# A change to a kernel

A Trainium2 kernel in raw Bass. Each change is traced through the code before it is run; then its result is given, and at the end why.

## The inputs

From the reference program:

~~~python
D_MODEL = 1024
BATCH = 1
SEQ = 512
DEPTH = 1
CHUNK = 64
CONV_CH = 512
CONV_WIDTH = 31
HG_HEADS = 4
HG_DK = 128
HG_DV = 128
HG_WIDTH = HG_HEADS * HG_DK
SB_HEADS = 8
SB_DH = 64
SB_WIDTH = SB_HEADS * SB_DH
N_BRANCH = 3
D_FF = 4 * D_MODEL
QBLK = 128
EPS = 1e-6
IN_SIZES = (CONV_CH, CONV_CH, HG_WIDTH, HG_WIDTH, HG_HEADS * HG_DV, HG_HEADS * HG_DV,
            SB_WIDTH, SB_WIDTH, SB_WIDTH, N_BRANCH * D_MODEL)
D_IN = int(sum(IN_SIZES))
SPLIT_IDX = [int(v) for v in np.cumsum(IN_SIZES)[:-1]]
_first_inputs = first_inputs
_narrow_inputs = first_inputs
DEPTH_2 = 2
N_HEADS = 8
HEAD_DIM = 128
D_ATTN = N_HEADS * HEAD_DIM
Q_BLOCK = 128
FORGET_BIAS = 2.0
D_RNN = D_MODEL
N_RNN_BLOCKS = 16
RNN_BLOCK = D_RNN // N_RNN_BLOCKS
CONV_WIDTH_2 = 4
LRU_C = 8.0
D_FF_2 = 2816
NORM_EPS = 1e-6
N_IN = 3 * D_ATTN + N_HEADS + 2 * D_RNN + 2 * D_MODEL
_drawn_inputs = setup_inputs
def setup_inputs(seed=0):
    out = dict(first_inputs(seed))
    for name, value in second_inputs(seed + 1).items():
        if name != "x":
            out[name + "_2"] = value
    return out
def setup_inputs(seed=0):
    import zlib
    import numpy as np
    out = dict(_drawn_inputs(seed))
    spreads = {}
    factors = {'gate_b': 4.997,
     'conv_ln_b': 3.172,
     'sb_qn_g': 4.384,
     'sb_kn_g': 3.059,
     'ffn1_norm_2': 4.953,
     'mix_norm_2': 4.656,
     'q_norm_2': 8.0,
     'k_norm_2': 8.0,
     'conv_b_2': 2.959,
     'lru_b_a_2': 8.0,
     'lru_b_x_2': 8.0,
     'ffn2_norm_2': 5.709}
    for name, (base, spread) in spreads.items():
        noise = np.random.default_rng([zlib.crc32(name.encode()), seed]).standard_normal(out[name].shape)
        drawn = base * np.exp(spread * noise) if base else spread * noise
        out[name] = __import__('jax').numpy.asarray(drawn.astype(out[name].dtype))
    for name, factor in factors.items():
        out[name] = (out[name] * factor).astype(out[name].dtype)
    return out
~~~

## The kernel

This version passes the check below. Parts that the changes do not touch are left out, as marked.

~~~python
from contextlib import ExitStack, contextmanager
import concourse.bass as bass
from concourse import mybir
F32 = mybir.dt.float32
F32R = mybir.dt.float32r
I8 = mybir.dt.int8
ALU = mybir.AluOpType
ACT = mybir.ActivationFunctionType
AX_X = mybir.AxisListType.X
P = 128
S = 512
D = 1024
KT = D // P
TT = S // P
RING = 3
# ... lines 16 to 18 left out
MOD_RING = 8
# ... lines 20 to 38 left out
TOK = S // 2
# ... lines 40 to 72 left out
        self.ring = 2
        self.shift = 0
    def at(self, more=0):
        value = self.n + more
        for register, per in self.turns:
            value = register * per + value
        return value
    def widen(self):
        self.ring, self.shift = WIDE, (2 - self.n) % WIDE
# ... lines 82 to 91 left out
        self.aux = Count()
# ... lines 93 to 129 left out
        self.rounded = Count()
        self.rt = Count()
        self.sc = Count()
        self.scaled = Count()
        self.scan = Count()
        self.spl = Count()
        self.sums = Count()
        self.squares = Count()
        self.singles = Count()
        self.sq = Count()
# ... lines 140 to 153 left out
                      self.rounded, "rt": self.rt, "sc": self.sc, "scaled": self.scaled, "scan": self.scan, "spl": self.spl, "singles": self.singles, "sq": self.sq, "split": self.split, "sums": self.sums, "squares": self.squares, "t": self.t, "tiles": self.tiles, "turn":
# ... lines 155 to 157 left out
    before = {k: v.n for k, v in counts.named.items()}
# ... lines 159 to 168 left out
def need(eng, sem, value):
    if not isinstance(value, int) or value > 0:
        eng.wait_ge(sem, value)
def build(nc, x_t, c_row, par1, par2, lru, forget, mod_w, first, stream, cum_rows, out_t):
    with ExitStack() as ctx:
        def sb(name, shape, dt=F32):
            return ctx.enter_context(nc.sbuf_tensor(name, shape, dt))
        def sem(name):
            return ctx.enter_context(nc.semaphore(name))
        ps = ctx.enter_context(nc.psum_tensor("ps", [P, 8, S], F32))
        raw = sb("raw", [P, RING, D])
        w_hi = sb("w_hi", [P, RING, D], F32R)
        w_lo = sb("w_lo", [P, RING, D], F32R)
        a_hi, a_lo = sb("a_hi", [P, KT, S], F32R), sb("a_lo", [P, KT, S], F32R)
        b_hi, b_lo = sb("b_hi", [P, KT, S], F32R), sb("b_lo", [P, KT, S], F32R)
        xres = sb("xres", [P, KT, S])
        params = sb("params", [P, max(N_PAR1, N_PAR2)])
        cols = sb("cols", [P, 128])
# ... lines 187 to 191 left out
        before = sb("before", [P, P])
# ... lines 193 to 195 left out
        sgate = sb("sgate", [P, 2, S])
# ... lines 197 to 221 left out
        modp = cols[:, 8:56]
        scale1 = cols[:, 56:64]
        scale2 = cols[:, 64:72]
        keep = cols[:, 72:76]
        q_col = cols[:, 76:77]
        eps_col = cols[:, 77:78]
# ... lines 228 to 233 left out
        ones_p = ones[:, 0:P]
        N0 = ARENA - BRANCH - 4 * S
        rt, tt, sq_sum = area(N0, S), area(N0 + S, 2, S), area(N0 + 3 * S, S)
# ... lines 237 to 307 left out
        x_turns = [gate_s23, up_s23, both_s4, area(2 * S, D)]
        neg_cum_f = row_tile[0:HEADS, :]
        f_row, f_abs, f_quads = probs[0:HEADS, 0, :], probs[0:HEADS, 1, :], probs[:, 1, :]
        c_loaded, par_loaded, x_loaded, lru_loaded, out_stored = sem("c_loaded"), sem("par_loaded"), sem("x_loaded"), sem("lru_loaded"), sem("out_stored")
        x_part_loaded = [sem(f"x_part_loaded{i}") for i in range(4)]
        first_loaded = [sem(f"first_loaded{k}") for k in range(KT)]
        masks_ready, c_spread = sem("masks_ready"), sem("c_spread")
        even_squares, pair_squares, first_summed, first_rt, x_scaled, first_ready = (
            sem("even_squares"), sem("pair_squares"), sem("first_summed"), sem("first_rt"), sem("x_scaled"), sem("first_ready"))
        mod_loaded = [sem(f"mod_loaded{i}") for i in range(MOD_RING)]
        late_loaded = [sem(f"late_loaded{i}") for i in range(2)]
        raw_loaded = [sem(f"raw_loaded{i}") for i in range(RING)]
        mod_used, mod_ready, c_ready, consts_ready = sem("mod_used"), sem("mod_ready"), sem("c_ready"), sem("consts_ready")
        hi_ready, lo_ready = sem("hi_ready"), sem("lo_ready")
        tiles_done, act_evacuated, dve_evacuated, aux_evacuated = (
            sem("tiles_done"), sem("act_evacuated"), sem("dve_evacuated"), sem("aux_evacuated"))
        tile_scaled = sem("tile_scaled")
        sq_ready, x_sq_ready, x_sq_added = sem("sq_ready"), sem("x_sq_ready"), sem("x_sq_added")
        square_full, square_split = sem("square_full"), sem("square_split")
        stat_done, rt_ready, normalised = sem("stat_done"), sem("rt_ready"), sem("normalised")
        t_ready, op_rounded, op_ready, hidden_ready = sem("t_ready"), sem("op_rounded"), sem("op_ready"), sem("hidden_ready")
        conv_ready, mean_done, centred = sem("conv_ready"), sem("mean_done"), sem("centred")
        gelu_ready, lru_scanned = sem("gelu_ready"), sem("lru_scanned")
        keep_asked, keep_ready, log_asked, log_ready = sem("keep_asked"), sem("keep_ready"), sem("log_asked"), sem("log_ready")
        decay_asked, decay_ready, level_ready, level_done, level_merged, head_done = (
            sem("decay_asked"), sem("decay_ready"), sem("level_ready"), sem("level_done"), sem("level_merged"), sem("head_done"))
        z_done, z_read, log1p_ready, sp_ready, arg_done, diag_ready, a_ready, sigmoid_ready = (
            sem("z_done"), sem("z_read"), sem("log1p_ready"), sem("sp_ready"), sem("arg_done"), sem("diag_ready"), sem("a_ready"),
            sem("sigmoid_ready"))
        spl_logged, spl_ready = (
            sem("spl_logged"), sem("spl_ready"))
        f_asked, f_logged, cum_ready, cum_stored, cum_spread = (
            sem("f_asked"), sem("f_logged"), sem("cum_ready"), sem("cum_stored"), sem("cum_spread"))
        gates_done, lru_ready, root_asked, root_ready = sem("gates_done"), sem("lru_ready"), sem("root_asked"), sem("root_ready")
        halves_turned = sem("halves_turned")
        forget_loaded = sem("forget_loaded")
        fast_loaded = [sem(f"fast_loaded{j}") for j in range(6)]
# ... lines 345 to 350 stand in the diff
        first_copied = sem("first_copied")
        xn_ready, xn_rounded, turns_made, turns_rounded, turns_ready = (
            sem("xn_ready"), sem("xn_rounded"), sem("turns_made"), sem("turns_rounded"), sem("turns_ready"))
        scores_done, max_ready, exp_ready, probs_ready, turned, turned_copied = (
            sem("scores_done"), sem("max_ready"), sem("exp_ready"), sem("probs_ready"), sem("turned"), sem("turned_copied"))
        ENDS = [sum(SEGMENTS[:k + 1]) for k in range(PARTS + 1)]
        def fast_raw(part):
# ... lines 358 to 360 left out
        mlp_s23, mlp_s4 = gate_s23, both_s4[:, 0:S]
        def fast_units(part):
            if part == 0:
                w1, w2, d1, d2 = mlp_raw
                return [w1, w2, mlp_s23, mlp_s4, d1, d2]
            g1, g2, u1, u2, d1, d2 = fast_raw(part)
            return [g1, g2, gate_s23, u1, u2, up_s23, both_s4, d1, d2]
# ... lines 368 to 373 stand in the diff
        @block.sync
        def _(sp):
            def load_x(i):
                sp.dma_start(xres[:, 2 * i:2 * i + 2, :], x_t[:, 2 * i:2 * i + 2, :]).then_inc(x_part_loaded[i], 16)
            sp.dma_start(c_line, c_row).then_inc(c_loaded, 16)
            load_x(0)
            load_x(1)
# ... lines 381 to 389 left out
            for n in range(MOD_FIRST):
                load_mod(n)
                if n % 2:
                    sp.dma_start(first_w[:, n // 2, :], first[n // 2]).then_inc(first_loaded[n // 2], 16)
# ... lines 394 to 418 left out
            def load_groups(part, to, loaded, units):
# ... lines 420 to 428 left out
                with sp.Fori(1, TRIPS[part]) as i:
                    for j, unit in enumerate(units):
                        sp.wait_ge(fast_lo, i * LOWS[part] + (LOWERED[part] - LOWS[part] + unit + 1))
# ... lines 432 to 441 left out
            for m in range(KT):
                sp.wait_ge(dve_evacuated, V_TILES - KT + m + 1)
# ... lines 444 to 448 left out
        def _(pool):
# ... lines 450 to 547 left out
        def _(pe):
            c = Counts()
            def mm3(out, hi, lo, x_hi, x_lo, start, stop):
                pe.matmul(out, lo, x_hi, start=start, stop=False)
                pe.matmul(out, hi, x_lo, start=False, stop=False)
                return pe.matmul(out, hi, x_hi, start=False, stop=stop)
            def unit():
                pe.wait_ge(lo_ready, c.units.at(1))
                c.units.n += 1
                return (c.units.n - 1) % RING
            def bank_a():
                need(pe, act_evacuated, c.act.at(-1))
                c.act.n += 1
                return (c.act.n - 1) % 2
            def bank_v():
                need(pe, dve_evacuated, c.dve.at(1 - c.dve.ring))
                c.dve.n += 1
                return 2 + (c.dve.n - 1 + c.dve.shift) % c.dve.ring
            def tile(last):
                last.then_inc(tiles_done, 1)
                c.tiles.n += 1
            OF_A, OF_B = (a_hi, a_lo), (b_hi, b_lo)
            def project(bank, between=None, of=OF_A):
                s = unit()
                x_hi, x_lo = of
                for k in range(KT):
                    if between and k == KT // 2:
                        between()
                    w = slice(k * P, k * P + P)
                    last = mm3(ps[:, bank, :], w_hi[:, s, w], w_lo[:, s, w], x_hi[:, k, :], x_lo[:, k, :], k == 0, k == KT - 1)
                tile(last)
            def project_fresh(*banks, of=OF_A):
                slots = [unit() for _ in banks]
                x_hi, x_lo = of
                for k in range(KT):
                    pe.wait_ge(op_ready, c.op.at(k + 1))
                    w = slice(k * P, k * P + P)
                    last = [mm3(ps[:, bank, :], w_hi[:, s, w], w_lo[:, s, w], x_hi[:, k, :], x_lo[:, k, :], k == 0, k == KT - 1)
                            for s, bank in zip(slots, banks)]
                c.op.n += KT
                for made in last:
                    tile(made)
            def project_merged():
                x_hi, x_lo = OF_A
                slots, banks, last = [], [], [None, None]
# ... lines 593 to 641 left out
            def x_stats():
                need(pe, rt_ready, c.rt.at(0))
                need(pe, aux_evacuated, c.aux.at(0))
                need(pe, lru_scanned, c.scan.at(-1))
                pe.wait_ge(x_sq_added, c.sums.at(KT - 2))
                pe.matmul(ps[:, 7, :], ones_p, sq_sum, start=True, stop=False).then_inc(stat_done, 1)
                pe.wait_ge(x_sq_ready, c.squares.at(KT))
                pe.matmul(ps[:, 7, :], ones_p, tt[:, (KT - 1) % 2, :], start=False, stop=True).then_inc(stat_done, 1)
                c.sums.n += KT - 2
                c.squares.n += KT
                c.sq.n += 2
                c.rt.n += 1
# ... lines 654 to 812 left out
            def sb_pair(g, last_outs):
# ... lines 814 to 846 left out
                for m in range(4):
# ... lines 848 to 853 left out
                    project(bank_a(), beside_gate)
                    step(2 * m + 1)
                if g == 0:
                    pe.wait_ge(op_ready, c.op.at(0))
                def last_steps(m):
                    if g < 3:
                        step(8 + m)
                    elif m == 0:
# ... lines 862 to 864 left out
                if g == 3:
                    tile(outs(bank_a()))
                return outs
            pe.wait_ge(normalised, c.rt.at(0))
            pair_outs = None
            for g in range(4):
                pair_outs = sb_pair(g, pair_outs)
            c.dve.widen()
            for g in range(4):
# ... lines 874 to 889 stand in the diff
                s = (c.units.n + j) % RING
                for k in range(4):
                    w = slice(half * 4 * P + k * P, half * 4 * P + k * P + P)
                    x_hi, x_lo = operand(k)
                    last = mm3(out, w_hi[:, s, w], w_lo[:, s, w], x_hi, x_lo, k == 0, k == 3)
                last.then_inc(fast_done, 1)
            def turn(n):
                return lambda k: (t_hi[:, k, n, :], t_lo[:, k, n, :])
            t_1, t_3, t_4, t_2 = (turn(n) for n in range(4))
            def b_1a(k):
                return b_hi[:, k, 0:TOK], b_lo[:, k, 0:TOK]
            def b_2a(k):
                return b_hi[:, 4 + k, 0:TOK], b_lo[:, 4 + k, 0:TOK]
            def b_2b(k):
                return b_hi[:, 4 + k, TOK:S], b_lo[:, 4 + k, TOK:S]
            def mlp_chunk(first):
                left, right = slice(0, TOK), slice(TOK, S)
                x, z, y, w = UP_BANKS
                if first:
                    pe.wait_ge(act_evacuated, c.act.at(0))
                else:
                    pe.wait_ge(mlp_relu, c.relu.at(0))
                fast_product(ps[:, x, left], 0, 0, b_1a)
# ... lines 913 to 971 left out
            def fast_chunk(first):
                left, right = slice(0, TOK), slice(TOK, S)
# ... lines 974 to 1025 left out
            def lru_gates(pair):
# ... lines 1027 to 1037 left out
                def quarter(t, rows, turned):
                    cols = rows if not turned else low if rows == high else high
# ... lines 1040 to 1098 left out
            for layer in range(LAYERS):
# ... lines 1100 to 1121 left out
                for m in range(0, KT, 2):
                    if m:
                        gates()
                    else:
                        c.op.n += KT
                        pe.wait_ge(op_ready, c.op.at(0))
# ... lines 1128 to 1136 left out
                pe.wait_ge(op_ready, c.op.at(0))
                for m in range(KT):
                    project(bank_v(), of=OF_B)
# ... lines 1140 to 1142 left out
                pe.wait_ge(dve_evacuated, merged_tiles)
                for m in range(2, KT):
                    project(bank_v())
                ffn()
        @block.scalar
        def _(act):
            c = Counts()
            table = ["none"]
            def logs():
                if table[0] != "logs":
                    act.preload_act_table_set("natural_log_exp_and_others")
                    table[0] = "logs"
            def round_unit(slot, loaded):
                act.wait_ge(raw_loaded[slot], loaded)
                act.activation(w_hi[:, slot, :], raw[:, slot, :], ACT.Copy).then_inc(hi_ready, 1)
            def tick(ahead=0):
# ... lines 1159 to 1167 stand in the diff
                c.act.n += 1
            def evacuate_scaled(out, func, bias=0.0):
                act.wait_ge(tile_scaled, c.scaled.at(1))
                act.activation(out, ps[:, c.act.n % 2, :], func, bias=bias).then_inc(act_evacuated, 1)
                if func != ACT.Identity:
                    table[0] = "evicted"
                c.scaled.n += 1
                c.tiles.n += 1
                c.act.n += 1
            def pass_v(n=1):
                c.tiles.n += n
                c.dve.n += n
            def raw_hi(g, m, passed):
                act.wait_ge(dve_evacuated, c.dve.at(m + 1 - passed))
                act.activation(b_hi[:, m, :], xres[:, m, :], ACT.Identity, scale=par(PAR2, g, m)).then_inc(op_rounded, 1)
                c.op.n += 1
            def square(tile):
                need(act, stat_done, c.sq.at(-1))
                act.activation(spare_square(c.sq.n), tile, ACT.Square).then_inc(sq_ready, 1)
                c.sq.n += 1
            def full_square(tile):
                need(act, square_split, c.split.at(0))
                act.activation(sq_sum, tile, ACT.Square).then_inc(square_full, 1)
                c.split.n += 1
                c.sq.n += 1
            def inverse_rms(n, late=0, sign=1.0):
                logs()
                act.wait_ge(stat_done, c.sq.at(-late))
                need(act, normalised, c.rt.at(0))
                act.activation(rt, ps[:, 7, :], ACT.Ln, bias=eps_col, scale=sign / n)
                act.drain()
                act.activation(rt, rt, ACT.Exp, scale=-0.5).then_inc(rt_ready, 1)
                c.rt.n += 1
            def round_tiles(dst, ks, shift=None):
                need(act, tiles_done, c.tiles.at(0))
                for k in ks:
                    act.wait_ge(t_ready, c.t.at(1))
                    t = tt[:, c.t.n % 2, :]
                    if shift is None:
                        act.activation(dst[:, k, :], t, ACT.Copy).then_inc(op_rounded, 1)
                    else:
                        act.activation(dst[:, k, :], t, ACT.Identity, bias=shift[:, k:k + 1]).then_inc(op_rounded, 1)
                    c.t.n += 1
            def x_square(k):
                if k >= 2:
                    act.wait_ge(x_sq_added, c.sums.at(max(k - 2, 1)))
                act.activation(tt[:, k % 2, :], xres[:, k, :], ACT.Square).then_inc(x_sq_ready, 1)
                if k == KT - 1:
                    c.sums.n += KT - 2
            act.preload_act_table_set("silu_and_others")
            def first_square(k):
                act.wait_ge(x_part_loaded[k // 2], 16)
                act.activation(first_sq[:, k, :], xres[:, k, :], ACT.Square).then_inc(even_squares, 1)
# ... lines 1221 to 1227 left out
            act.activation(keep, keep, ACT.Exp).then_inc(keep_ready, 1)
# ... lines 1229 to 1232 left out
            act.activation(rt, rt, ACT.Exp, scale=-0.5).then_inc(first_rt, 1)
# ... lines 1234 to 1392 left out
            def sb_step(g, n):
# ... lines 1394 to 1398 left out
                if n < 8:
# ... lines 1400 to 1408 left out
                    act.activation(e, e, ACT.Ln, bias=one_col).then_inc(log1p_ready, 1)
                    c.z.n += 1
                if n >= 2:
# ... lines 1412 to 1417 left out
                    act.activation(sb_a[i][j][:, 0:P], sb_diag[b], ACT.Exp).then_inc(a_ready, 1)
                    c.a.n += 1
            for g in range(4):
                for m in range(4):
                    tick()
                    sb_step(g, 2 * m)
                    if m == 0:
                        act.wait_ge(dve_evacuated, c.dve.at(0))
                    gate, first = (sgate[:, m, :], KT) if m < 2 else (sb_gate(2 * g + m - 2), 2 * KT)
# ... lines 1427 to 1431 left out
                if g == 3:
                    for k in range(3):
                        act.activation(b_hi[:, k, :], sb_out[:, k, :], ACT.Copy).then_inc(op_rounded, 1)
# ... lines 1435 to 1437 left out
                    act.activation(b_hi[:, 3, :], sb_out[:, 3, :], ACT.Copy).then_inc(op_rounded, 1)
                act.drain()
                act.activation(sgate[:, :, :], sgate[:, :, :], ACT.Sigmoid).then_inc(sigmoid_ready, 1)
                table[0] = "evicted"
                if g < 3:
                    pass_v(2)
                    evacuate(sb_out[:, g, :], ACT.Copy)
            def round_merged(merged, k, passed):
                act.wait_ge(dve_evacuated, c.dve.at(k + 1 - passed))
                act.activation(a_hi[:, k, :], merged[:, k, :], ACT.Copy).then_inc(op_rounded, 1)
            for g in range(4):
                tick()
                if g < 2:
                    half = (hg_q, hg_v)[g]
                    act.activation(half, half, ACT.Sigmoid).then_inc(sigmoid_ready, 1)
                    table[0] = "evicted"
                pass_v(2)
                if g:
                    round_merged(xres, 2 * g - 2, 2 * g + 2)
                    round_merged(xres, 2 * g - 1, 2 * g + 2)
            tick()
            for k in (KT - 2, KT - 1):
                round_merged(xres, k, KT)
            def project_v(n):
                for m in range(n):
                    tick()
# ... lines 1464 to 1484 stand in the diff
                tick(ahead=1)
                tick(ahead=2)
                inverse_rms(D, sign=-1.0)
            def raw_after_project(g):
                logs()
                for m in range(KT):
                    tick()
                    pass_v()
                    if m:
                        raw_hi(g, m - 1, m + 1)
                        x_square(m - 1)
                tick()
                raw_hi(g, KT - 1, KT)
                x_square(KT - 1)
                raw_rms()
            def raw_after_down(g):
                logs()
                tick()
                pass_v(4)
# ... lines 1504 to 1506 left out
                pass_v(4)
# ... lines 1508 to 1511 left out
                for k in range(KT):
                    x_square(k)
                raw_rms()
            def load_layer(layer):
                act.wait_ge(op_ready, c.op.at(0))
                act.dma_start(params[:, 0:N_PAR2], par2[layer]).then_inc(par_loaded, 16)
                act.dma_start(arena[:, 0:2 * KT * HALF], lru[layer]).then_inc(lru_loaded, 16)
                act.dma_start(forget_w[:, :, :], forget[layer]).then_inc(forget_loaded, 16)
            c.op.n += KT + 4 + HG_HEADS + 4 + KT
# ... lines 1521 to 1527 stand in the diff
                    tick()
# ... lines 1529 to 1540 stand in the diff
            def round_turns(k):
                act.wait_ge(turns_made, 4 * c.part.n + k + 1)
                act.activation(t_hi[:, k, :, :].rearrange("p a b -> p (a b)"), x_turns[k], ACT.Copy).then_inc(turns_rounded, 1)
            def mlp_round(j, chunk):
                raw_at = {0: 0, 1: 1, 4: 2, 5: 3}
                if j in raw_at:
                    act.wait_ge(mlp_loaded[raw_at[j]], c.mlp_raw.at(16 * chunk + 16))
                if j in (1, 2, 3):
                    act.wait_ge(mlp_summed, c.mlp_sums.at(4 * chunk + {1: 2, 2: 4, 3: 4}[j]))
                slot, n = (ENDS[0] + j) % RING, S if j == 3 else D
                act.activation(w_hi[:, slot, 0:n], fast_units(0)[j], ACT.Copy).then_inc(fast_hi, 1)
            def mlp_chunk(last):
                act.wait_ge(fast_done, c.fast.at(2))
                mlp_round(3, 0)
                act.activation(gate_m1, ps[:, UP_BANKS[0], 0:TOK], ACT.Copy).then_inc(mlp_copied, 1)
# ... lines 1556 to 1559 left out
                def next_unit(j):
                    if not last:
                        mlp_round(j, 1)
                    elif j < LEAD:
# ... lines 1564 to 1567 left out
                for m in (1, 0):
                    act.wait_ge(mlp_ready, c.mlp_ready.at(2 - m))
                    act.activation(sgate[:, m, :], ps[:, UP_BANKS[2 * m], :], ACT.Relu).then_inc(mlp_relu, 1)
# ... lines 1571 to 1574 left out
                pass_v(4)
                act.wait_ge(tiles_done, c.tiles.at(0))
                next_unit(1)
                pass_v(4)
                act.wait_ge(tiles_done, c.tiles.at(0))
                next_unit(2)
                if not last:
                    for m in range(2):
                        relu_square(0, m)
                c.fast.n += MLP_TILES
                c.mlp_raw.n += 16
# ... lines 1586 to 1593 stand in the diff
            pass_v(4)
            tick()
            pass_v(4)
            mlp_up(0, lambda m: round_turns(2) if m == 0 else None)
            for u in range(2):
                need(act, tiles_done, c.tiles.at(0))
                mlp_round(u, 0)
                if u == 0:
                    round_turns(3)
                c.units.n += 1
                pass_v(4)
# ... lines 1605 to 1613 left out
            def gate_tiles(ticks, beside=lambda m: None):
# ... lines 1615 to 1620 left out
            def round_xn(k):
                act.wait_ge(xn_ready, 4 * (c.part.n - 1) + k + 1)
                act.activation(q11_hi[:, k, :], x_turns[k][:, 0:TOK], ACT.Copy)
                act.activation(a_hi[:, 4 + k, :], x_turns[k][:, S:2 * S], ACT.Copy).then_inc(xn_rounded, 1)
            def fast_round(j, chunk):
                raw_at = {0: 0, 1: 1, 3: 2, 4: 3, 7: 4, 8: 5}
                if j in raw_at:
                    act.wait_ge(fast_loaded[raw_at[j]], c.fast_raw.at(16 * chunk + 16))
                if j in (1, 2, 6):
                    act.wait_ge(gate_summed, c.gate_sums.at(4 * chunk + {1: 2, 2: 4, 6: 4}[j]))
                if j in (4, 5, 6):
                    act.wait_ge(up_summed, c.up_sums.at(4 * chunk + {4: 2, 5: 4, 6: 4}[j]))
                slot = (ENDS[c.part.n] + j) % RING
                act.activation(w_hi[:, slot, :], fast_units(c.part.n)[j], ACT.Copy).then_inc(fast_hi, 1)
            def fast_silu(m):
                bank = fast_banks(c.part.n)[2 * m]
                act.wait_ge(gate_ready, c.gate_ready.at(2 - m))
                act.activation(sgate[:, m, :], ps[:, bank, :], ACT.Silu).then_inc(gate_silu, 1)
                table[0] = "evicted"
            def copy_first(bank, to):
                act.activation(to, ps[:, bank, 0:TOK], ACT.Copy).then_inc(first_copied, 1)
# ... lines 1642 to 1762 left out
            def queries_keys_values(g, beside, ticked=False):
                for n in range(4):
# ... lines 1765 to 1767 left out
                    dst, name = ((q_h, "b_q"), (k_h, "b_k"))[n // 2]
                    dst = dst[g % 2][:, n % 2, :]
# ... lines 1770 to 1796 left out
            def recurrent_in(t, j, scaled=False):
                if t == 0:
                    need(act, conv_ready, c.conv.at(0))
                (evacuate_scaled if scaled else evacuate)(xr[:, t, TAPS_2 - 1:TAPS_2 - 1 + S], ACT.Identity,
                                                          bias=par(PAR2, "b_xr", 2 * j + t))
# ... lines 1802 to 1919 left out
        def _(dve):
            c = Counts()
            def v_tile():
                dve.wait_ge(tiles_done, c.tiles.at(1))
                c.tiles.n += 1
                c.dve.n += 1
                return ps[:, 2 + (c.dve.n - 1 + c.dve.shift) % c.dve.ring, :]
# ... lines 1927 to 1933 left out
            def add_square(k):
                if k == 0 or k == KT - 1:
                    return
                dve.wait_ge(x_sq_ready, c.squares.at(k + 1))
                dve.tensor_tensor(sq_sum, tt[:, 0, :] if k == 1 else sq_sum, tt[:, k % 2, :], ALU.add).then_inc(x_sq_added, 1)
                dve.drain()
# ... lines 1940 to 1969 left out
            def norm(hi, lo, scale, shift=None, beside=None):
                def scaled(k):
                    ins = dve.scalar_tensor_tensor(tt[:, (c.t.n + k) % 2, :], xres[:, k, :], scale[:, k:k + 1], rt, ALU.mult, ALU.mult)
                    return ins.then_inc(t_ready, 1)
                scaled(0)
                dve.drain()
                for k in range(KT):
                    if beside:
                        beside(k)
                    if k + 1 < KT:
                        scaled(k + 1)
                    elif beside is None:
                        dve.memset(cols[:, 126:127], 0.0).then_inc(normalised, 1)
                    t = tt[:, (c.t.n + k) % 2, :]
                    if shift is None:
                        low_part(lo[:, k, :], hi[:, k, :], t).then_inc(op_ready, 1)
                    else:
                        dve.wait_ge(op_rounded, c.rounded.at(1))
                        c.rounded.n += 1
                        dve.scalar_tensor_tensor(lo[:, k, :], t, shift[:, k:k + 1], hi[:, k, :].bitcast(F32), ALU.add, ALU.subtract
                                                 ).then_inc(op_ready, 1)
                    dve.drain()
                c.t.n += KT
# ... lines 1993 to 2015 left out
            for n in range(MOD_FIRST):
                unit, u = mod_stage[:, n % MOD_RING, :], n // 2 if n % 2 else KT + n // 2
# ... lines 2018 to 2208 left out
            def later_unit(u):
                unit = late_stage[u % 2]
# ... lines 2211 to 2215 left out
            def sb_pair(g):
                steps = [(i, j) for j in (3, 2, 1, 0) for i in range(2)]
                need(dve, arg_done, c.arg.at(0))
                for n in range(10):
# ... lines 2220 to 2232 left out
                    if n < 8:
# ... lines 2234 to 2242 left out
                        dve.tensor_tensor(lo, t, hi.bitcast(F32), ALU.subtract).then_inc(sp_ready, 1)
                        c.z.n += 1
            dve.drain()
            for g in range(4):
                pass_a(4)
                sb_pair(g)
                if g == 3:
                    for k in range(TT):
                        low_part(b_lo[:, k, :], b_hi[:, k, :], sb_out[:, k, :]).then_inc(op_ready, 1)
# ... lines 2252 to 2257 left out
            def gated_split(merged, gate, sigmoids=None):
                for m in range(KT):
# ... lines 2260 to 2262 left out
                    if m:
                        low_part(a_lo[:, m - 1, :], a_hi[:, m - 1, :], merged[:, m - 1, :]).then_inc(op_ready, 1)
                dve.drain()
                low_part(a_lo[:, KT - 1, :], a_hi[:, KT - 1, :], merged[:, KT - 1, :]).then_inc(op_ready, 1)
            gated_split(xres, sb_gate, HG_HEADS + 5)
            dve.wait_ge(x_loaded, 16)
            def add_tile(m, scale):
                y = v_tile()
                dve.scalar_tensor_tensor(xres[:, m, :], y, scale, xres[:, m, :], ALU.mult, ALU.add).then_inc(dve_evacuated, 1)
            def add_tiles(scales, squares=False, beside=lambda n: None):
                for n, (m, scale) in enumerate(scales):
                    if squares and m == KT - 1:
                        add_square(m - 1)
                    add_tile(m, scale)
                    beside(n)
                    if squares and 0 < m < KT - 1:
                        add_square(m - 1)
            def add_raw(scales, g, each):
                for m, scale in scales:
                    add_tile(m, scale)
                    dve.drain()
                    if m:
                        raw_low(g, m - 1)
                        if each:
                            add_square(m - 1)
                raw_low(g, KT - 1)
                if not each:
                    for k in range(KT - 1):
# ... lines 2291 to 2300 stand in the diff
                dve.tensor_copy(a_hi[:, n, :], t)
                dve.drain()
                dve.tensor_tensor(a_lo[:, n, :], t, a_hi[:, n, :].bitcast(F32), ALU.subtract).then_inc(hidden_ready, 1)
            def mlp_up(half, passed=False):
                for m in range(2):
                    if passed:
                        c.act.n += 1
                    else:
                        pass_a()
                    dve.wait_ge(act_evacuated, c.act.at(0))
                    t = tt[:, m, :]
                    dve.tensor_tensor(t, sgate[:, m, :], sgate[:, m, :], ALU.mult)
                    dve.drain()
                    dve.wait_ge(relu_squared, c.relu_sq.at(1))
                    c.relu_sq.n += 1
                    n = 2 * half + m
                    dve.tensor_tensor(a_lo[:, n, :], t, a_hi[:, n, :].bitcast(F32), ALU.subtract).then_inc(hidden_ready, 1)
            def turn_step(k, n):
                x_1a, x_1b, x_2a, x_2b = (x_turns[k][:, i * TOK:i * TOK + TOK] for i in range(4))
                dve.drain()
                if n == 0:
                    dve.tensor_tensor(x_1a, x_1b, x_1a, ALU.subtract)
                if n == 1:
                    dve.tensor_tensor(x_1b, x_2b, x_1b, ALU.subtract)
                if n == 2:
                    dve.tensor_tensor(x_2b, x_2b, x_1a, ALU.subtract)
                if n == 3:
                    dve.tensor_tensor(x_2a, x_2a, x_2b, ALU.subtract).then_inc(turns_made, 1)
            def turn_sums(k):
                for n in range(4):
                    turn_step(k, n)
# ... lines 2332 to 2339 stand in the diff
            def combine(banks, tiles, m1, u4):
                x, z, y, w = blocks(banks)
                dve.wait_ge(fast_done, c.fast.at(tiles))
                dve.tensor_tensor(sum_u2, m1, z[1], ALU.add)
                dve.drain()
                dve.tensor_tensor(sum_u3, sum_u2, w[0], ALU.add)
                dve.tensor_tensor(u4, sum_u2, y[1], ALU.add)
# ... lines 2347 to 2349 left out
            def combine_last(banks, tiles, m1, u4):
                x, z = blocks(banks)[0:2]
# ... lines 2352 to 2355 left out
            def mlp_sum(n, chunk):
                one, two = mlp_raw[0:2]
                dve.drain()
                if n == 0:
                    for j in range(2):
                        dve.wait_ge(mlp_loaded[j], c.mlp_raw.at(16 * chunk + 16))
                    if chunk:
                        dve.wait_ge(fast_lo, c.fast_lo.at(3))
                    dve.tensor_tensor(mlp_s23[:, S:2 * S], one[:, 0:S], two[:, 0:S], ALU.subtract).then_inc(mlp_summed, 1)
                if n == 1:
                    dve.tensor_tensor(two[:, 0:S], two[:, 0:S], two[:, S:2 * S], ALU.add).then_inc(mlp_summed, 1)
                if n == 2:
                    dve.tensor_tensor(mlp_s23[:, 0:S], two[:, 0:S], one[:, 0:S], ALU.subtract).then_inc(mlp_summed, 1)
                if n == 3:
                    if chunk:
                        dve.wait_ge(fast_lo, c.fast_lo.at(4))
                    dve.tensor_tensor(mlp_s4, one[:, S:2 * S], mlp_s23[:, 0:S], ALU.subtract).then_inc(mlp_summed, 1)
            def mlp_step(half, m, step):
# ... lines 2374 to 2378 left out
                if step == 1:
                    dve.wait_ge(relu_squared, c.relu_sq.at(m + 1))
                    dve.tensor_tensor(a_lo[:, n, :], t, a_hi[:, n, :].bitcast(F32), ALU.subtract).then_inc(hidden_ready, 1)
            def mlp_chunk(last):
# ... lines 2383 to 2385 left out
                def beside(n):
                    if last and n < 4:
                        mlp_step(1, n // 2, n % 2)
                    if not last and n < 4:
                        mlp_sum(n, 1)
# ... lines 2391 to 2458 left out
            def sums(kind, first, end, chunk):
# ... lines 2460 to 2611 left out
            def mask_own(g):
                blocks = own_bias[:, g % 2, :, :].rearrange("p h (j t) -> p (h j) t", t=P)
                bias = key_bias[:, 2 * g:2 * g + 2, :].rearrange("p h (j t) -> p (h j) t", t=P)
# ... lines 2615 to 2824 left out
        at = 3 * D + HEADS
# ... lines 2826 to 2877 left out
~~~

## The check

Each version is built for the chip and then run in the instruction-level simulator with its race detector on. The run must end, and the outputs must be finite and agree with the reference within bounds. A version can fail by a data race, a semaphore race, a deadlock, NaN or inf, wrong values, a read of memory that it has not written, or a refusal by the build. The simulator fills memory that was never written with NaN and refuses most reads of bytes that still belong to an earlier tile.

## Change 1, to the kernel above

~~~diff
--- before.py
+++ after.py
@@ -345,6 +345,10 @@
         mlp_loaded = [sem(f"mlp_loaded{j}") for j in range(4)]
         mlp_summed, mlp_copied, mlp_ready, mlp_relu = sem("mlp_summed"), sem("mlp_copied"), sem("mlp_ready"), sem("mlp_relu")
         down_half, relu_squared = sem("down_half"), sem("relu_squared")
+        half_done, half_added, half_squared, half_stat, half_rt = (
+            sem("half_done"), sem("half_added"), sem("half_squared"), sem("half_stat"), sem("half_rt"))
+        half_scaled, half_rounded, half_low, x_whole = sem("half_scaled"), sem("half_rounded"), sem("half_low"), sem("x_whole")
+        left, right = slice(0, TOK), slice(TOK, S)
         fast_hi, fast_lo, fast_done = sem("fast_hi"), sem("fast_lo"), sem("fast_done")
         gate_summed, up_summed = sem("gate_summed"), sem("up_summed")
         gate_ready, gate_silu, up_read, down_read = sem("gate_ready"), sem("gate_silu"), sem("up_read"), sem("down_read")
@@ -368,6 +372,10 @@
         def fast_banks(part):
             return [2 + (FAST_BANK[part] + i) % WIDE for i in range(4)]
         FAST_BANK = (None, 0, 0, 2, 0)
+        LAST_BANKS = (3, 2)
+        half_inverse = {0: ps[:, 7, left], TOK: ps[:, 6, right]}
+        def half_t(k, half):
+            return (tt[:, 0, :], tt[:, 1, :], sq_sum)[k % 3][:, half]
         UP_BANKS = [0, 1, 6, 7]
         DOWN_ORDER = (2, 3, 1, 0, 1, 0, 2, 3)
         block = ctx.enter_context(nc.Block())
@@ -874,16 +882,62 @@
                 project_half(0, None, g == 0)
             c.op.n += 4
             project_merged()
-            for m in range(2, KT):
+            for m in range(2, KT - 1):
                 project(bank_v())
-            x_stats()
+            need(pe, rt_ready, c.rt.at(0))
+            need(pe, aux_evacuated, c.aux.at(0))
+            need(pe, lru_scanned, c.scan.at(-1))
+            first_bank, last_slot = bank_v(), unit()
+            assert first_bank == LAST_BANKS[0]
+            def last_tile(half, ks):
+                last_bank = LAST_BANKS[half == right]
+                for k in ks:
+                    w = slice(k * P, k * P + P)
+                    made = mm3(ps[:, last_bank, half], w_hi[:, last_slot, w], w_lo[:, last_slot, w], a_hi[:, k, half], a_lo[:, k, half],
+                               k == 0, k == KT - 1)
+                return made
+            last_tile(left, range(KT)).then_inc(half_done, 1)
+            pe.wait_ge(x_sq_added, c.sums.at(KT - 2))
+            pe.matmul(half_inverse[0], ones_p, sq_sum[:, left], start=True, stop=False)
+            pe.matmul(half_inverse[TOK], ones_p, sq_sum[:, right], start=True, stop=False).then_inc(stat_done, 1)
+            pe.wait_ge(dve_evacuated, c.dve.at(-1))
+            last_tile(right, [0])
+            pe.wait_ge(half_squared, 1)
+            pe.matmul(half_inverse[0], ones_p, tt[:, 1, left], start=False, stop=True).then_inc(half_stat, 1)
+            tile(last_tile(right, range(1, KT)))
+            def project_halves(*banks):
+                slots = [unit() for _ in banks]
+                for half in (left, right):
+                    for k in range(KT):
+                        if half == left:
+                            pe.wait_ge(half_low, k + 1)
+                        else:
+                            pe.wait_ge(op_ready, c.op.at(k + 1))
+                        w = slice(k * P, k * P + P)
+                        last = [mm3(ps[:, bank, half], w_hi[:, s, w], w_lo[:, s, w], b_hi[:, k, half], b_lo[:, k, half], k == 0, k == KT - 1)
+                                for s, bank in zip(slots, banks)]
+                        if half == left and k == 0:
+                            pe.wait_ge(x_sq_ready, c.squares.at(KT))
+                            pe.matmul(half_inverse[TOK], ones_p, tt[:, 1, right], start=False, stop=True).then_inc(stat_done, 1)
+                c.sums.n += KT - 2
+                c.squares.n += KT
+                c.sq.n += 2
+                c.rt.n += 1
+                c.op.n += KT
+                for made in last:
+                    tile(made)
             def mlp_up():
                 project(bank_a(), of=OF_B)
                 project(bank_a(), of=OF_B)
             c.dve.ring = WIDE
-            project_fresh(bank_a(), bank_a(), of=OF_B)
+            project_halves(bank_a(), bank_a())
             for chunk in range(1, MLP_PLAIN):
-                mlp_up()
+                if chunk == 1:
+                    c.act.n += 1
+                    project(6, of=OF_B)
+                    project(bank_a(), of=OF_B)
+                else:
+                    mlp_up()
                 down((chunk - 1) % 2)
             def fast_product(out, j, half, operand):
                 pe.wait_ge(fast_lo, c.fast_lo.at(j + 1))
@@ -1159,9 +1213,9 @@
                 need(act, tiles_done, c.tiles.at(ahead))
                 round_unit((c.units.n + LEAD) % RING, c.units.quarter(LEAD))
                 c.units.n += 1
-            def evacuate(out, func, bias=0.0, scale=1.0):
+            def evacuate(out, func, bias=0.0, scale=1.0, bank=None):
                 act.wait_ge(tiles_done, c.tiles.at(1))
-                act.activation(out, ps[:, c.act.n % 2, :], func, bias=bias, scale=scale).then_inc(act_evacuated, 1)
+                act.activation(out, ps[:, c.act.n % 2 if bank is None else bank, :], func, bias=bias, scale=scale).then_inc(act_evacuated, 1)
                 if func not in (ACT.Copy, ACT.Identity, ACT.Relu):
                     table[0] = "evicted"
                 c.tiles.n += 1
@@ -1464,21 +1518,53 @@
                     pass_v()
             def final_project():
                 logs()
-                for m in range(KT):
+                for m in range(KT - 1):
                     if m:
                         tick()
                     pass_v()
                     if m >= 2:
                         act.wait_ge(dve_evacuated, c.dve.at(-2))
                         x_square(m - 2)
-            def norm(dst, shift):
-                logs()
-                for k in range(KT - 2, KT):
-                    act.wait_ge(dve_evacuated, c.dve.at(k + 1 - KT))
-                    x_square(k)
-                c.sq.n += 2
-                inverse_rms(D)
-                round_tiles(dst, range(KT), shift)
+                act.wait_ge(dve_evacuated, c.dve.at(-1))
+                x_square(KT - 3)
+                tick()
+                act.wait_ge(dve_evacuated, c.dve.at(0))
+                x_square(KT - 2)
+                pass_v()
+            def half_rms(half):
+                inverse = half_inverse[half.start]
+                act.activation(inverse, inverse, ACT.Ln, bias=eps_col, scale=1.0 / D)
+                act.drain()
+                return act.activation(inverse, inverse, ACT.Exp, scale=-0.5)
+            def norm_halves(dst, shift):
+                act.wait_ge(half_added, 1)
+                act.wait_ge(x_sq_added, c.sums.at(KT - 3))
+                act.activation(tt[:, 1, left], xres[:, KT - 1, left], ACT.Square).then_inc(half_squared, 1)
+                act.wait_ge(half_stat, 1)
+                half_rms(left).then_inc(half_rt, 1)
+                def whole(k, half):
+                    if k % 4 < 2:
+                        at = k // 4 * S + half.start
+                        act.activation(x_turns[k % 4][:, at:at + TOK], half_t(k, half), ACT.Identity, bias=shift[:, k:k + 1]).then_inc(x_whole, 1)
+                for k in range(KT):
+                    act.wait_ge(half_scaled, k + 1)
+                    act.activation(dst[:, k, left], half_t(k, left), ACT.Identity, bias=shift[:, k:k + 1]).then_inc(half_rounded, 1)
+                    whole(k, left)
+                    if k == 1:
+                        act.wait_ge(dve_evacuated, c.dve.at(0))
+                        act.activation(tt[:, 1, right], xres[:, KT - 1, right], ACT.Square).then_inc(x_sq_ready, 1)
+                        c.sums.n += KT - 2
+                        c.sq.n += 2
+                    if k == 4:
+                        act.wait_ge(stat_done, c.sq.at(0))
+                        half_rms(right).then_inc(rt_ready, 1)
+                        c.rt.n += 1
+                tick()
+                for k in range(KT):
+                    act.wait_ge(t_ready, c.t.at(1))
+                    act.activation(dst[:, k, right], half_t(k, right), ACT.Identity, bias=shift[:, k:k + 1]).then_inc(op_rounded, 1)
+                    whole(k, right)
+                    c.t.n += 1
             def raw_rms():
                 c.split.n += 1
                 c.sq.n += 1
@@ -1521,7 +1607,7 @@
             act.wait_ge(op_ready, c.op.at(0))
             act.dma_start(xres[:, :, :], x_t).then_inc(x_loaded, 16)
             final_project()
-            norm(b_hi, modp[:, 3 * KT:4 * KT])
+            norm_halves(b_hi, modp[:, 3 * KT:4 * KT])
             c.op.n += KT
             def down():
                 for u in range(2):
@@ -1529,12 +1615,13 @@
                     pass_v(4)
             def relu_square(half, m):
                 act.activation(a_hi[:, 2 * half + m, :], sgate[:, m, :], ACT.Square).then_inc(relu_squared, 1)
-            def mlp_up(half, beside=lambda m: None):
+            def mlp_up(half, beside=lambda m: None, ticked=False, first_bank=None):
                 for m in range(2):
-                    tick()
+                    if m or not ticked:
+                        tick()
                     beside(m)
                     need(act, hidden_ready, c.hid.at(0))
-                    evacuate(sgate[:, m, :], ACT.Relu)
+                    evacuate(sgate[:, m, :], ACT.Relu, bank=None if m else first_bank)
                     act.drain()
                     relu_square(half, m)
                 c.hid.n += 2
@@ -1586,8 +1673,8 @@
                 c.mlp_sums.n += 4
                 c.mlp_ready.n += 2
                 c.hid.n += 2
-            mlp_up(0)
-            mlp_up(1, lambda m: round_turns(0) if m == 0 else None)
+            mlp_up(0, ticked=True)
+            mlp_up(1, lambda m: round_turns(0) if m == 0 else None, first_bank=6)
             load_layer(0)
             tick()
             round_turns(1)
@@ -2291,10 +2378,49 @@
                         add_square(k)
                 split_sum()
             c.sq.n += 3 * HG_HEADS + CT + 2
-            add_tiles([(m, modp[:, 2 * KT + m:2 * KT + m + 1]) for m in range(KT)], True)
+            for m in range(KT - 1):
+                if m == KT - 2:
+                    add_square(m - 1)
+                add_tile(m, modp[:, 2 * KT + m:2 * KT + m + 1])
+                if 0 < m < KT - 2:
+                    add_square(m - 1)
+            add_square(KT - 2)
+            def add_half(y, half):
+                return dve.scalar_tensor_tensor(xres[:, KT - 1, half], y[:, half], modp[:, 3 * KT - 1:3 * KT], xres[:, KT - 1, half],
+                                                ALU.mult, ALU.add)
+            dve.wait_ge(half_done, 1)
+            add_half(ps[:, LAST_BANKS[0], :], left).then_inc(half_added, 1)
+            def norm_half(half, shift, beside=lambda k: None):
+                first = half == left
+                def scaled(k):
+                    dve.scalar_tensor_tensor(half_t(k, half), xres[:, k, half], scale2[:, k:k + 1], half_inverse[half.start], ALU.mult, ALU.mult
+                                             ).then_inc(half_scaled if first else t_ready, 1)
+                scaled(0)
+                for k in range(KT):
+                    if k + 1 < KT:
+                        scaled(k + 1)
+                    elif not first:
+                        dve.memset(cols[:, 126:127], 0.0).then_inc(normalised, 1)
+                    beside(k)
+                    dve.drain()
+                    if first:
+                        dve.wait_ge(half_rounded, k + 1)
+                    else:
+                        dve.wait_ge(op_rounded, c.rounded.at(1))
+                        c.rounded.n += 1
+                    dve.scalar_tensor_tensor(b_lo[:, k, half], half_t(k, half), shift[:, k:k + 1], b_hi[:, k, half].bitcast(F32),
+                                             ALU.add, ALU.subtract).then_inc(half_low if first else op_ready, 1)
+            def add_right(k):
+                if k == 1:
+                    v_tile()
+                    add_half(ps[:, LAST_BANKS[1], :], right).then_inc(dve_evacuated, 1)
+                    dve.drain()
+            dve.wait_ge(half_rt, 1)
             dve.drain()
+            norm_half(left, modp[:, 3 * KT:4 * KT], add_right)
             take_rt()
-            norm(b_hi, b_lo, scale2, modp[:, 3 * KT:4 * KT])
+            norm_half(right, modp[:, 3 * KT:4 * KT])
+            c.t.n += KT
             def hidden(part, m, t):
                 n = 2 * part + m
                 dve.drain()
@@ -2332,8 +2458,11 @@
             def whole_x(k, i):
                 dve.tensor_tensor(x_turns[k][:, i * S:i * S + S], b_hi[:, 4 * i + k, :].bitcast(F32), b_lo[:, 4 * i + k, :].bitcast(F32), ALU.add)
             def mlp_turns(k):
-                whole_x(k, 0)
-                whole_x(k, 1)
+                if k == 0:
+                    dve.wait_ge(x_whole, 8)
+                if k > 1:
+                    whole_x(k, 0)
+                    whole_x(k, 1)
                 turn_sums(k)
             def blocks(banks):
                 return [[ps[:, b, h * TOK:h * TOK + TOK] for h in range(2)] for b in banks]
~~~

### Trace

1. The diff, hunk by hunk.
 - Nine semaphores and build-level `left`/`right`.
 - `LAST_BANKS = (3, 2)`; `half_inverse` is bank 7 left and bank 6 right; `half_t` rotates over `tt[:,0]`, `tt[:,1]`, `sq_sum`.
 - PE: the last final-projection tile is split in two halves, `x_stats` is inlined, `project_halves` replaces `project_fresh`, and chunk 1's first up tile goes to bank 6.
 - ACT: `evacuate` takes `bank`; the loop of `final_project` is shortened; `norm_halves` replaces `norm`; `mlp_up` takes `ticked` and `first_bank`.
 - DVE: the add loop is opened up, with `norm_half` run twice. `mlp_turns` skips `whole_x` for k = 0, 1, which ACT now writes into `x_turns`.

2. Does the assert hold, and is the bank free? `widen` sets the shift to `(2 - n) % WIDE`, so tile i after it takes bank 2 + (i+2) % WIDE. The `pass_v(2)` calls in four groups give 8 tiles, so the last projection tile is i = 15. With WIDE = 4 (banks 2 to 5, consistent with 0, 1, 6, 7 in `UP_BANKS`) that is 2 + 17 % 4 = 3, which equals `LAST_BANKS[0]`. Tile 14 has bank 2. The right half goes to bank 2 after `pe.wait_ge(dve_evacuated, c.dve.at(-1))`, which is tile 14's evacuation. The definition of WIDE is left out; the figures agree.

3. Squares, counts relative to this phase. DVE for m = 0..6: `add_square` runs for k = 1..4 after tiles 2..5, for k = 5 before tile 6, and for k = 6 after it, giving six `x_sq_added`. ACT: in the loop, m = 2 waits for 1 evacuation and m = 6 for 5. Then `at(-1)` with n = 7 is 6 for k = 5, and `at(0)` is 7 for k = 6. DVE waits for square 5 before tile 6, and square 5 needs only tile 5 and `add_square(3)`, which DVE issues before tile 5. No cycle there.

4. Is `tt[:,1,left]` still being read when ACT squares tile 7 left? `act.wait_ge(x_sq_added, c.sums.at(KT - 3))` asks for 5, so `add_square(5)` has read slot 1. `half_added` orders xres. PE waits `half_squared` and finishes bank 7 with `half_stat`. ACT then runs Ln, drain and Exp in place and raises `half_rt`. DVE's first scaling waits for it. Scaling 1 overwrites `tt[:,1,left]` and scaling 2 overwrites `sq_sum[:,left]`. Both PE reads precede the `half_stat` increment, and the Trainium skill says matmuls complete in program order. Closed.

5. Rotation of three slots. At iteration k, `scaled(k+1)` writes the slot of tile k-2. Could ACT's `whole(k-2)` still read it, since it follows the `half_rounded` increment? Iteration k-1 waited `half_rounded` >= k, which is round k-1, issued after `whole(k-2)` on ACT, a strict FIFO in the skill's ScalarE account. For k = 2, scaling 3 into slot 0: `half_rounded` = 2 follows `whole(0)`. At k = 6, scaling 7 goes into slot 1: round 5 follows `whole(4)`. DVE's own low part of k-2 precedes the drain in k-1. The right pass repeats this with `op_rounded`.

6. The right half's chain. At DVE k = 1, `add_right` waits for tile 8 in `tiles_done`. PE raises it after `half_stat` only, without needing any left low part. ACT at k = 1 first raises `half_rounded` = 2, then waits for 8 evacuations and squares into `tt[:,1,right]`, the eighth `x_sq_ready`. PE, after left k = 0, waits for that 8 and closes bank 6, the second `stat_done`. ACT at k = 4 waits `c.sq.at(0)` with n raised by 2. To reach k = 4 it needs `half_scaled` = 5, issued at DVE k = 3, which needs `half_rounded` = 3. PE is not in that loop. No deadlock.

7. Accumulation. In banks 0 and 1 the left half completes before the right half's `start`, which per the skill clears bits over the bank but not data. The left sums are finished and stay. Banks 7 and 6 each hold one open group with nothing else between its two matmuls. Bank 3 left and bank 2 right are separate banks. Sound.

8. Collisions and operand rules. DVE scaling reads xres and one PSUM tensor, which is legal. ACT writes fp32 to PSUM. While DVE reads bank 7, PE writes 0, 1, 2 and 6, and ACT turns to bank 6. DVE reads bank 6 only after `rt_ready`. Was bank 6 free for the first stat? The merged tiles' `op_ready` waits come after the earlier phase's PSUM readers on DVE and ACT, and `aux_evacuated`, `lru_scanned` and `rt_ready` remain; the earlier bank 6 users are left out.

9. `project(6, of=OF_B)` overwrites `half_inverse[TOK]`. `project_halves` has waited for the eighth `op_ready`, raised by DVE after scaling 7 and a drain, so every read is over. It skips `bank_a`, but `c.act.n += 1` keeps the count. With N the first index, indices N, N+1 use banks 0, 1; N+2 uses 6; N+3 uses bank 1 and waits for N+2 evacuations, covering N+1. Index N+4 in bank 0 waits for N+3, covering both N and N+2. ACT passes `first_bank=6` to the second `mlp_up` for m = 0 only, matching. `mlp_chunk(first)` waits for all evacuations before bank 6 serves again.

10. Ticks. Six in the loop, one after square 5 (7 tiles), one in `norm_halves` (8 tiles); `ticked=True` removes the first of `mlp_up`. The total is unchanged. The unit rounded in `norm_halves` replaces the last tile's slot only after `tile(last_tile(right, ...))`. The old `round_tiles` wait on `tiles_done` is gone: could b_hi still be read? The tick on 7 tiles follows every earlier OF_B matmul, and final tiles use a_hi. Closed.

11. `x_turns`. For k = 0, 1, 4, 5 the offsets are 0, 0, S, S plus 0 or TOK; both halves make 8 increments, matching `dve.wait_ge(x_whole, 8)`. The value t + shift equals what hi + lo rebuilt. ACT now writes `gate_s23` and `up_s23` earlier. Their arena neighbours are left out. Earlier DVE readers such as `gated_split` finish before the merged `op_ready`, so no printed reader is exposed.

12. Remaining counts. `t_ready`, `op_ready` and `op_rounded` get 8 each from the right pass, and `normalised` one. The table set is loaded by `logs()` in `final_project`, and only Square, Copy and Identity intervene before Ln and Exp. `take_rt` is left out but is fed the same `rt_ready`.

13. No printed line yields a fault. The riskiest access is `project(6)` over the inverse in bank 6, closed by the eighth `op_ready` wait. The residual risk is arena overlap of the earlier `x_turns` writes. The expected result is a pass.

Verdict before the run: it passes the check (chance of passing: 77 in 100).

### Result

The version passed the check. It also gave the right result on a Trainium2 chip.

## Why change 1 passed

A near version failed with a data race:

~~~text
PsumBankConflict: PSUM bank conflict (core 0): DVE READ(ps) and the earlier PE WRITE(ps) both use PSUM bank 3, partitions 0-31, and nothing orders them: the earlier instruction is PE instruction #2385 and engine DVE is only synchronized with PE instructions through #2381.
Prior Instruction I-4309 :  PE Matmult out=[dt.float32@ps_set+1792:[[4096, 128], [1, 256]]] in=[dt.float32r@a_hi_set+256:[[4096, 128], [1, 256]], dt.float32r@w_hi_set:[[3072, 128], [1, 128]]] start_tensor_calc=False stop_tensor_calc=False tile_size=(128, 128) tile_position=(0, 0) 
[cut]
~~~

From that version to this one (the hunks that bear on the fault; 2 others are left out):

~~~diff
--- before.py
+++ after.py
@@ -373,7 +373,8 @@
             return [2 + (FAST_BANK[part] + i) % WIDE for i in range(4)]
         FAST_BANK = (None, 0, 0, 2, 0)
-        HALF_BANKS = (4, 5, 2)
+        LAST_BANKS = (3, 2)
+        half_inverse = {0: ps[:, 7, left], TOK: ps[:, 6, right]}
         def half_t(k, half):
-            return ps[:, HALF_BANKS[k % 3], half]
+            return (tt[:, 0, :], tt[:, 1, :], sq_sum)[k % 3][:, half]
         UP_BANKS = [0, 1, 6, 7]
         DOWN_ORDER = (2, 3, 1, 0, 1, 0, 2, 3)
@@ -887,6 +888,8 @@
             need(pe, aux_evacuated, c.aux.at(0))
             need(pe, lru_scanned, c.scan.at(-1))
-            last_bank, last_slot = bank_v(), unit()
+            first_bank, last_slot = bank_v(), unit()
+            assert first_bank == LAST_BANKS[0]
             def last_tile(half, ks):
+                last_bank = LAST_BANKS[half == right]
                 for k in ks:
                     w = slice(k * P, k * P + P)
@@ -896,8 +899,10 @@
             last_tile(left, range(KT)).then_inc(half_done, 1)
             pe.wait_ge(x_sq_added, c.sums.at(KT - 2))
-            pe.matmul(ps[:, 7, :], ones_p, sq_sum, start=True, stop=False).then_inc(stat_done, 1)
+            pe.matmul(half_inverse[0], ones_p, sq_sum[:, left], start=True, stop=False)
+            pe.matmul(half_inverse[TOK], ones_p, sq_sum[:, right], start=True, stop=False).then_inc(stat_done, 1)
+            pe.wait_ge(dve_evacuated, c.dve.at(-1))
             last_tile(right, [0])
             pe.wait_ge(half_squared, 1)
-            pe.matmul(ps[:, 7, left], ones_p, tt[:, 1, left], start=False, stop=True).then_inc(half_stat, 1)
+            pe.matmul(half_inverse[0], ones_p, tt[:, 1, left], start=False, stop=True).then_inc(half_stat, 1)
             tile(last_tile(right, range(1, KT)))
             def project_halves(*banks):
@@ -2384,11 +2390,9 @@
                                                 ALU.mult, ALU.add)
             dve.wait_ge(half_done, 1)
-            last_bank = 2 + (c.dve.n + c.dve.shift) % c.dve.ring
-            assert last_bank not in HALF_BANKS
-            add_half(ps[:, last_bank, :], left).then_inc(half_added, 1)
+            add_half(ps[:, LAST_BANKS[0], :], left).then_inc(half_added, 1)
             def norm_half(half, shift, beside=lambda k: None):
                 first = half == left
                 def scaled(k):
-                    dve.scalar_tensor_tensor(half_t(k, half), xres[:, k, half], scale2[:, k:k + 1], ps[:, 7, half], ALU.mult, ALU.mult
+                    dve.scalar_tensor_tensor(half_t(k, half), xres[:, k, half], scale2[:, k:k + 1], half_inverse[half.start], ALU.mult, ALU.mult
                                              ).then_inc(half_scaled if first else t_ready, 1)
                 scaled(0)
@@ -2409,5 +2413,6 @@
             def add_right(k):
                 if k == 1:
-                    add_half(v_tile(), right).then_inc(dve_evacuated, 1)
+                    v_tile()
+                    add_half(ps[:, LAST_BANKS[1], :], right).then_inc(dve_evacuated, 1)
                     dve.drain()
             dve.wait_ge(half_rt, 1)
~~~

The rule comes from the message and the PSUM skill page: two engines' accesses to one bank × quadrant must be ordered, even at disjoint columns.

The fragile place is the split final tile. After `half_done`, DVE's `add_half` reads the left half of its bank while PE goes on to `last_tile(right, [0])`. In the near version both halves used one `last_bank`. The message shows it: `ps_set+1792` is 3 × 512 + 256, the right half of bank 3, with `a_hi_set+256` as the k = 0 operand. PE #2381 through which DVE is synchronized fits the last left matmul; one statistics matmul and the three of `mm3` then end at #2385. The part of the message shown does not print the DVE instruction; among the printed lines only `add_half(..., left)` reads bank 3 after `half_done` without waiting for the finished tile.

Here `last_bank = LAST_BANKS[half == right]` puts the left half in bank 3 and the right in bank 2. Bank 2 held tile 14, and `pe.wait_ge(dve_evacuated, c.dve.at(-1))` asks for 15 evacuations, so DVE has finished reading it. `add_right` reads bank 2 only after `v_tile()`.

`half_inverse` applies the same split to the statistics: DVE reads bank 7 left while PE closes, and ACT transforms, bank 6 right. The near version kept both halves in bank 7; whether that too would be refused was not run. This version passed in the simulator and, separately, on the chip.

The trace in hindsight. Step 2 decided it: it put the left half in bank 3, the right in bank 2, and closed the reuse of bank 2 with the wait for tile 14's evacuation. Step 7 named the two as separate banks, and step 8 covered banks 7 and 6. Left-out lines carried part of step 2 (the definition of WIDE), step 8 (earlier users of bank 6), step 11 (arena neighbours of `x_turns`) and step 12 (`take_rt`). The pass settles these doubts for this run: the assert on bank 3 held, and no conflict appeared in bank 6 or in the earlier `x_turns` writes.

To carry over. When one matmul tile is split so that another engine reads the first half while PE writes the second, check that the halves share no PSUM bank × quadrant (or are ordered), and that the previous reader of the second half's bank × quadrant is waited for.
